# Two-layer transformer with sparse attentions, memory cross-attention and gated feed-forward

A Trainium2 kernel in raw Bass, and a series of changes to it. Each change is traced through the code, then its result is given.

Each of two layers streams 69 weight units through a ring of three buffers: SP loads a unit into `raw`, ACT rounds it into `w_hi`, Pool subtracts to get `w_lo`, and PE multiplies high and low parts in three matmuls per product. ACT and DVE share the evacuation of PSUM, the norms, the gates and the softmax, while PE does the transposes and matmuls in eight PSUM banks. Large SBUF regions such as `Y`, `R` and `W` are reused under several names as the layer advances. Order comes mostly from semaphores wrapped in `Signal`, whose `at(l, n)` gives the count for event n of layer l, and from `link`, which makes an engine wait for its own last instruction. After the loop SP waits on `h_done` and stores `h` to `out`.

## The inputs

The reference program's inputs, by name, type and shape:

~~~text
x: float32 [1, 512, 1024]
mem: float32 [1, 256, 1024]
positions: int32 [1, 512]
norm_mix_pre: float32 [2, 1024]
norm_mix_post: float32 [2, 1024]
w_in: float32 [2, 1024, 2840]
w_out: float32 [2, 1024, 1024]
cmp_pe_k: float32 [2, 32, 64]
cmp_pe_v: float32 [2, 32, 64]
cmp_wk1: float32 [2, 2048, 256]
cmp_wk2: float32 [2, 256, 64]
cmp_wv1: float32 [2, 2048, 256]
cmp_wv2: float32 [2, 256, 64]
norm_x_pre: float32 [2, 1024]
norm_x_post: float32 [2, 1024]
norm_mem: float32 [2, 1024]
x_wq: float32 [2, 1024, 1024]
x_wk: float32 [2, 1024, 1024]
x_wv: float32 [2, 1024, 1024]
x_wo: float32 [2, 1024, 1024]
norm_ffn_pre: float32 [2, 1024]
norm_ffn_post: float32 [2, 1024]
ffn_w_up: float32 [2, 1024, 5632]
ffn_conv_w: float32 [2, 3, 2816]
ffn_conv_b: float32 [2, 2816]
ffn_w_down: float32 [2, 2816, 1024]
~~~

## The kernel

This version passes the check below. Parts that the changes do not touch are left out, as marked.

~~~python
import numpy as np
import concourse.bass as bass
from concourse import mybir
from contextlib import ExitStack
F32 = mybir.dt.float32
F32R = mybir.dt.float32r
I32 = mybir.dt.int32
ACT = mybir.ActivationFunctionType
ALU = mybir.AluOpType
AX = mybir.AxisListType
P = 128
D = 1024
S = 512
T = S // P
KD = D // P
DEPTH = 2
HD = 64
NPROJ = 2840
FF = 2816
NF = FF // P
MEM = 256
EPS = 1e-6
NEG = -1e30
NCMP = 31
CMPP = 32
MQ, MK, MV = 0, 256, 512
NQ, NKC, NVC, NKS, NVS, NKW, NVW = 768, 1280, 1408, 1536, 1664, 1792, 1920
NG, SQ, SK, SV = 2048, 2072, 2328, 2584
RING = 3
UW = 2048
U_IN, U_CMP, U_OUT, U_XK, U_XV, U_XQ, U_XO, U_UP, U_DOWN = 0, 12, 16, 20, 24, 28, 32, 36, 58
UNITS = 69
assert UNITS % RING == 0
IN_W = [512] * 5 + [280]
ITEMS = [(h, "moba") for h in range(4)] + [(4 + h, k) for h in range(8) for k in ("cmp", "sel", "win")]
NI = T * len(ITEMS)
SB_OFF = [0, 512, 896, 1152]
SB_W = [512, 384, 256, 128]
SB_ALL = 1280
def item_keys(i):
    return CMPP if ITEMS[i % len(ITEMS)][1] == "cmp" else P * (i // len(ITEMS) + 1)
def item_rows(i):
    return CMPP if ITEMS[i % len(ITEMS)][1] == "cmp" else P
def item_width(i):
    return P if ITEMS[i % len(ITEMS)][1] == "cmp" else P * (i // len(ITEMS) + 1)
def blk_bank(b):
    return b if b < 4 else (4, 5, 6, 7, 0, 1)[(b - 4) % 6]
def row_broadcast(vec, l):
    return vec[l].unsqueeze(0).broadcast_to([P, vec.shape[1]])
class Signal:
    def __init__(self, sem, per_layer, start=0):
        self.sem, self.per_layer, self.start, self.seen = sem, per_layer, start, 0
    def at(self, l, n):
        return l * self.per_layer + (n + self.start)
def build(nc, x, mem, positions, norm_mix_pre, norm_mix_post, w_in, w_out, cmp_pe_k, cmp_pe_v,
# ... lines 56 to 59 left out
    with ctx:
        place = [(nc.sbuf_base + 63) // 64 * 64]
        def region(nbytes):
            at = place[0]
            place[0] += (nbytes + 31) // 32 * 32
            assert place[0] <= nc.sbuf_usable_end, place
            return at
        def view(name, shape, dt, offset):
            return nc.alloc_sbuf_tensor_at(name, shape, dt, offset=offset)
        def new(name, shape, dt=F32):
            return view(name, shape, dt, region(int(np.prod(shape[1:])) * 4))
# ... lines 71 to 74 left out
        X = region(2 * KD * S * 4)
# ... lines 76 to 79 left out
        Y = region(T * NPROJ * 4)
        proj = view("proj", [P, T, NPROJ], F32, Y)
        m_hi = view("m_hi", [P, KD, MEM], F32R, Y)
        m_lo = view("m_lo", [P, KD, MEM], F32R, Y + 8192)
        xqT = view("xqT", [P, KD, S], F32, Y + 16384)
        xkT = view("xkT", [P, KD, MEM], F32, Y + 32768)
        gain_row = view("gain_row", [P, D], F32, Y + 40960)
        gT = view("gT", [P, NF, S], F32, Y)
        R = region(T * D * 4)
        rows = view("rows", [P, T, D], F32, R)
        rope_tmp = view("rope_tmp", [P, 4, T * 64], F32, R)
        twice = view("twice", [P, T, 4, 2, HD], F32, R + 4096)
        xb = view("xb", [P, 16 * 62], F32, R)
        xb_hi = view("xb_hi", [P, 16 * 62], F32R, R + 3968)
        xb_lo = view("xb_lo", [P, 16 * 62], F32R, R + 7936)
        w2 = view("w2", [P, 2, 2, HD], F32, R + 11904)
        cg = view("cg", [P, 2, 256], F32, R + 12928)
        cgT = view("cgT", [P, 2, 62], F32, R + 14976)
        kc_rows = view("kc_rows", [32, 2, HD], F32, R + 15488)
        rope_tmp2 = view("rope_tmp2", [32, 4, 16], F32, R + 16000)
        vec_rows = view("vec_rows", [P, 2, P], F32, R + 8192)
        vec_a, vec_b = vec_rows[:, 0, :], vec_rows[:, 1, :]
        M = region(2 * D * 4)
        mem_rows = view("mem_rows", [P, 2, D], F32, M)
        xv = view("xv", [P, 2, D], F32, M)
        gain_row_ffn = view("gain_row_ffn", [P, D], F32, M)
        W = region(6 * S * 4)
        prob = view("prob", [P, 3, S], F32, W)
        probT = view("probT", [P, 3, S], F32, W + 3 * S * 4)
        sb_sp = view("sb_sp", [P, SB_ALL], F32, W)
        sb_tmp = view("sb_tmp", [P, SB_ALL], F32, W + SB_ALL * 4)
        xprob = view("xprob", [P, 2, MEM], F32, W)
        xprobT = view("xprobT", [P, 2, 2, S], F32, W + 4096)
        conv = view("conv", [P, 3, S], F32, W)
        gel = view("gel", [P, 3, S], F32, W + 3 * S * 4)
        stage = view("stage", [P, 5, P], F32, W)
        ident = new("ident", [P, P])
        ident_r = new("ident_r", [P, P], F32R)
        causal = new("causal", [P, P], F32R)
# ... lines 119 to 122 left out
        cmp_mask = new("cmp_mask", [P, T, CMPP], F32R)
        cmp_valid = new("cmp_valid", [P, T])
        vecs = new("vecs", [P, 152])
        sums = new("sums", [P, 40])
        est = new("est", [P, 40])
        rstd = new("rstd", [P, 40])
# ... lines 129 to 142 left out
        banks = ctx.enter_context(nc.psum_tensor("banks", [P, 8 * 512], F32))
        def bank(b, n=512, at=0, rows_=P):
            return banks[0:rows_, b * 512 + at:b * 512 + at + n]
        signals = {}
        def signal(name, per_layer, start=0):
            s = Signal(ctx.enter_context(nc.semaphore(name)), per_layer, start)
            signals[name] = s
            return s
        def plain(name):
            return ctx.enter_context(nc.semaphore(name))
        pro_x, pro_pos, pro_const, pro_rope, pro_dve, pro_act, pro_pool = (
            plain(n) for n in ("pro_x", "pro_pos", "pro_const", "pro_rope", "pro_dve", "pro_act", "pro_pool"))
        stored = plain("stored")
        dve_chain, act_chain = plain("dve_chain"), plain("act_chain")
        raw_landed = [plain(f"raw_landed{i}") for i in range(RING)]
        hi_made = signal("hi_made", UNITS)
        lo_made = signal("lo_made", UNITS, RING)
        unit_used = signal("unit_used", UNITS, RING)
        vecs_landed = signal("vecs_landed", 128)
        w2_landed = signal("w2_landed", 32)
        mem_landed = signal("mem_landed", 16)
        gain_landed = [signal(f"gain_landed{i}", 16) for i in range(3)]
        vecs_T = signal("vecs_T", 2)
        vecs_ready = signal("vecs_ready", 2)
        pre_est = signal("pre_est", 12)
        post_est = signal("post_est", 12)
        mem_est = signal("mem_est", 2)
        mem_normed = signal("mem_normed", 2)
        h_done = signal("h_done", 12)
        rows_done = signal("rows_done", 12)
        aT_psum = signal("aT_psum", 32)
        aT_hi = signal("aT_hi", 32)
        aT_lo = signal("aT_lo", 32)
        mT_psum = signal("mT_psum", KD)
        mT_hi = signal("mT_hi", KD)
        mT_lo = signal("mT_lo", KD)
        proj_psum = signal("proj_psum", 18)
        proj_act = signal("proj_act", 12)
        proj_dve = signal("proj_dve", 12)
        roped = signal("roped", 4)
        gated = signal("gated", 1)
        blk_psum = signal("blk_psum", 18)
        blk_act = signal("blk_act", 7)
# ... lines 186 to 188 left out
        cgT_psum = signal("cgT_psum", 2)
        cgT_ready = signal("cgT_ready", 2)
        cmp2_psum = signal("cmp2_psum", 2)
        kc_roped = signal("kc_roped", 1)
# ... lines 193 to 233 left out
        def inc(ins, s):
            made[id(s)] = made.get(id(s), 0) + 1
            return ins.then_inc(s.sem, 1)
        def unit_source(l, u):
            if u < U_CMP:
                c, kh = divmod(u, 2)
                return w_in[l].rearrange("(k p) n -> p k n", p=P)[:, 4 * kh:4 * kh + 4, 512 * c:512 * c + IN_W[c]]
            if u < U_OUT:
                w = (cmp_wk1, cmp_wv1)[(u - U_CMP) // 2]
                kh = (u - U_CMP) % 2
                return w[l].rearrange("(k p) n -> p k n", p=P)[:, 8 * kh:8 * kh + 8, :]
            for w, first, last in ((w_out, U_OUT, U_XK), (x_wv, U_XV, U_XQ), (x_wo, U_XO, U_UP), (ffn_w_down, U_DOWN, UNITS)):
                if first <= u < last:
                    k = 2 * (u - first)
                    return w[l].rearrange("(k p) n -> p k n", p=P)[:, k:k + 2, :]
            for w, first, last in ((x_wk, U_XK, U_XV), (x_wq, U_XQ, U_XO)):
                if first <= u < last:
                    m = 256 * (u - first)
                    return w[l].rearrange("(k p) n -> p k n", p=P)[:, :, m:m + 256]
            m = 256 * ((u - U_UP) // 2) + FF * ((u - U_UP) % 2)
            return ffn_w_up[l].rearrange("(k p) n -> p k n", p=P)[:, :, m:m + 256]
        def unit_view(buf, u):
            if u < U_CMP:
                n = IN_W[u // 2]
                return buf[:, u % RING, 0:4 * n].rearrange("p (k n) -> p k n", k=4)
            two = U_OUT <= u < U_XK or U_XV <= u < U_XQ or U_XO <= u < U_UP or u >= U_DOWN
            return buf[:, u % RING, :].rearrange("p (k n) -> p k n", k=2 if two else 8)
        def unit_width(u):
            return 4 * IN_W[u // 2] if u < U_CMP else UW
        def wait_unit(eng, l, u):
            eng.wait_ge(unit_used.sem, unit_used.at(l, u + 1))
        def wait_proj(eng, l, c, t):
            if t < 3:
                eng.wait_ge(proj_psum.sem, proj_psum.at(l, 3 * c + t + 1))
            else:
                wait_unit(eng, l, U_IN + 2 * c + 1)
        def wait_out(eng, l, post, t):
            if t < 3:
                eng.wait_ge(out_psum.sem, out_psum.at(l, 3 * post + t + 1))
            else:
                wait_unit(eng, l, (U_XK, U_UP, UNITS)[post] - 1)
        def wait_xv(eng, l, b):
            if b < 3:
                eng.wait_ge(xv_psum.sem, xv_psum.at(l, b + 1))
            else:
                wait_unit(eng, l, U_XQ - 1)
        def wait_cols(eng, l, done, n, u, m):
            if m == 0:
                eng.wait_ge(done.sem, done.at(l, n + 1))
            else:
                wait_unit(eng, l, u)
        def proj_parts(c, t):
            b = c % 2 * 4 + t
            pairs = proj[:, t, NQ:NQ + 512].rearrange("p (m g d) -> p g m d", g=2, d=HD)
            if c == 1:
                return [(bank(b, 256), proj[:, t, MV:MV + 256]),
                        (bank(b, 256, 256).rearrange("p (m d) -> p m d", d=HD), pairs[:, 0])]
            if c == 2:
                return [(bank(b, 256).rearrange("p (m d) -> p m d", d=HD), pairs[:, 1]),
                        (bank(b, 256, 256).rearrange("p (m d) -> p m d", d=HD).unsqueeze(2).broadcast_to([P, 4, 2, HD]),
                         twice[:, t])]
            return [(bank(b, IN_W[c]), proj[:, t, 512 * c:512 * c + IN_W[c]])]
        block = ctx.enter_context(nc.Block())
        @block.sync
        def _(sp):
            sp.dma_start(h[:], x[0].rearrange("(t p) d -> p t d", p=P)).then_inc(pro_x, 16)
            with sp.Fori(0, DEPTH) as l:
                for u in range(UNITS):
                    sp.wait_ge(lo_made.sem, l * UNITS + (u + 1))
                    sp.dma_start(unit_view(raw, u), unit_source(l, u)).then_inc(raw_landed[u % RING], 16)
            sp.wait_ge(h_done.sem, DEPTH * 12)
            sp.dma_start(out[0].rearrange("(t p) d -> p t d", p=P), h[:]).then_inc(stored, 16)
            sp.wait_ge(stored, 16)
        @block.gpsimd
        def _(pool):
            def link(ins, n):
                ins.then_inc(pro_pool, 1)
                pool.wait_ge(pro_pool, n)
            link(pool.memset(stage[:, 0:4, :], 0.0), 1)
            pool.memset(vec_rows[:], 0.0).then_inc(pro_pool, 1)
            pool.memset(ident[:], 0.0).then_inc(pro_pool, 1)
            pool.memset(strict_mul[:], 1.0).then_inc(pro_pool, 1)
            pool.memset(neg_tri[:], -1.0).then_inc(pro_pool, 1)
            pool.memset(neg_ones[:], -1.0).then_inc(pro_pool, 1)
            pool.memset(kcT[:], 0.0).then_inc(pro_pool, 1)
            link(pool.memset(cmp_valid[:], 1.0), 8)
            pool.affine_select(out=ident[:], in_=ident[:], compare_op=ALU.not_equal, fill=1.0, base=0,
                               pattern=[[-1, P]], channel_multiplier=1).then_inc(pro_pool, 1)
            pool.affine_select(out=stage[:, 1, :], in_=stage[:, 1, :], compare_op=ALU.is_ge, fill=NEG, base=0,
                               pattern=[[-1, P]], channel_multiplier=1).then_inc(pro_pool, 1)
            pool.affine_select(out=stage[:, 2, :], in_=stage[:, 2, :], compare_op=ALU.is_ge, fill=NEG, base=-1,
                               pattern=[[1, P]], channel_multiplier=-1).then_inc(pro_pool, 1)
            pool.affine_select(out=stage[:, 3, :].rearrange("p (t j) -> p t j", t=T),
                               in_=stage[:, 3, :].rearrange("p (t j) -> p t j", t=T),
                               compare_op=ALU.is_ge, fill=NEG, base=-31,
                               pattern=[[P, T], [-16, CMPP]], channel_multiplier=1).then_inc(pro_pool, 1)
            pool.affine_select(out=strict_mul[:], in_=strict_mul[:], compare_op=ALU.is_ge, fill=0.0, base=-1,
                               pattern=[[1, P]], channel_multiplier=-1).then_inc(pro_pool, 1)
            pool.affine_select(out=neg_tri[:], in_=neg_tri[:], compare_op=ALU.is_ge, fill=0.0, base=0,
                               pattern=[[-1, P]], channel_multiplier=1).then_inc(pro_pool, 1)
            link(pool.affine_select(out=cmp_valid[:], in_=cmp_valid[:], compare_op=ALU.is_ge, fill=0.0, base=-31,
                                    pattern=[[P, T]], channel_multiplier=1), 15)
            pool.tensor_copy(ident_r[:], ident[:]).then_inc(pro_pool, 1)
            pool.tensor_copy(causal[:], stage[:, 1, :]).then_inc(pro_pool, 1)
            pool.tensor_copy(strictT[:], stage[:, 2, :]).then_inc(pro_pool, 1)
            pool.tensor_copy(cmp_mask[:].rearrange("p t j -> p (t j)"), stage[:, 3, :]).then_inc(pro_pool, 1)
            pool.wait_ge(pro_pool, 19)
            pool.memset(nt[:, 0:1], 0.0).then_inc(lo_made.sem, RING)
            pool.memset(nt[:, 1:2], 0.0).then_inc(unit_used.sem, RING)
            pool.memset(den[:], 0.0).then_inc(pro_const, 1)
            with pool.Fori(0, DEPTH) as l:
                for u in range(UNITS):
                    n = unit_width(u)
                    pool.wait_ge(hi_made.sem, hi_made.at(l, u + 1))
                    inc(pool.tensor_tensor(w_lo[:, u % RING, 0:n], raw[:, u % RING, 0:n],
                                           w_hi[:, u % RING, 0:n].bitcast(F32), ALU.subtract), lo_made)
        @block.scalar
        def _(act):
            count = [0]
            def link(ins):
                count[0] += 1
                ins.then_inc(act_chain, 1)
                act.wait_ge(act_chain, count[0])
            def rms_estimate(src, junk, c, done):
                link(act.activation(junk, src, ACT.Square, accum_out=sums[:, c:c + 1]))
                link(act.activation(est[:, c:c + 1], sums[:, c:c + 1], ACT.Ln, scale=1.0 / D, bias=eps_t[:]))
                inc(act.activation(est[:, c:c + 1], est[:, c:c + 1], ACT.Exp, scale=-0.5), done)
            act.dma_start(pos_i[:, 0:4], positions.rearrange("b (t p) -> p (b t)", p=P), allow_slow_non_contiguous=True).then_inc(pro_pos, 16)
            act.wait_ge(pro_dve, 1)
            act.dma_start(pos_i[0:NCMP, 4:5],
                          positions[:, 16:S].rearrange("b (j c) -> (b j) c", c=16)[:, 15:16], allow_slow_non_contiguous=True).then_inc(pro_pos, 16)
            act.wait_ge(pro_rope, 1)
            act.activation(sin_t[:].rearrange("p a b -> p (a b)"), ang[:, 0, :], ACT.Sin).then_inc(pro_act, 1)
            act.activation(cos_t[:].rearrange("p a b -> p (a b)"), ang[:, 1, :], ACT.Sin).then_inc(pro_act, 1)
            act.wait_ge(pro_act, 2)
            act.wait_ge(pro_x, 16)
            act.wait_ge(pro_const, 1)
            act.preload_act_table_set("natural_log_exp_and_others")
            with act.Fori(0, DEPTH) as l:
                next_unit = [0]
                def cast_to(n):
                    while next_unit[0] < min(n, UNITS):
                        u = next_unit[0]
                        w = unit_width(u)
                        act.wait_ge(raw_landed[u % RING], l * (16 * UNITS // RING) + 16 * (u // RING + 1))
                        act.wait_ge(unit_used.sem, l * UNITS + (u + 1))
                        inc(act.activation(w_hi[:, u % RING, 0:w], raw[:, u % RING, 0:w], ACT.Copy), hi_made)
                        next_unit[0] += 1
                def hi_parts(inst, gain):
                    for k in range(KD):
                        act.wait_ge(aT_psum.sem, aT_psum.at(l, KD * inst + k + 1))
                        scale = vecs[:, gain + k:gain + k + 1] if gain is not None else 1.0
                        inc(act.activation(a_hi[:, k, :], bank(4 + k % 4), ACT.Copy, scale=scale), aT_hi)
                def post_and_pre(post, pre, casts=(0, 0, 0, 0, 0)):
                    for t in range(T + 1):
# ... lines 389 to 392 left out
                        if pre is not None and t:
                            act.wait_ge(h_done.sem, h_done.at(l, T * post + t))
                            rms_estimate(h[:, t - 1, :], rows[:, t - 1, :], T * pre + t - 1, pre_est)
                act.wait_ge(h_done.sem, h_done.at(l, 0))
                g = 0
                for vec in (norm_mix_pre, norm_x_pre, norm_mem, norm_ffn_pre):
                    act.dma_start(vec_a[g:g + 8, :], vec[l].rearrange("(k p) -> k p", p=P)).then_inc(vecs_landed.sem, 16)
                    g += 8
                for vec in (cmp_pe_k, cmp_pe_v):
                    act.dma_start(vec_a[g:g + 16, :], vec[l].rearrange("(q a) d -> q (a d)", a=2)).then_inc(vecs_landed.sem, 16)
                    g += 16
                act.dma_start(vec_b[0:66, :], ffn_conv_w[l].rearrange("w (f p) -> (w f) p", p=P)).then_inc(vecs_landed.sem, 16)
                act.dma_start(vec_b[66:88, :], ffn_conv_b[l].rearrange("(f p) -> f p", p=P)).then_inc(vecs_landed.sem, 16)
                act.dma_start(mem_rows[:], mem[0].rearrange("(t p) d -> p t d", p=P)).then_inc(mem_landed.sem, 16)
                cast_to(2)
                act.wait_ge(vecs_ready.sem, vecs_ready.at(l, 2))
                for t in range(T):
                    rms_estimate(h[:, t, :], rows[:, t, :], t, pre_est)
                hi_parts(0, 0)
                for c in range(6):
                    cast_to(2 * c + 4)
                    for t in (0, 1):
                        wait_proj(act, l, c, t)
                        for src, dst in proj_parts(c, t):
                            ins = act.activation(dst, src, ACT.Copy)
                        inc(ins, proj_act)
                act.wait_ge(proj_act.sem, proj_act.at(l, 12))
                act.wait_ge(proj_dve.sem, proj_dve.at(l, 12))
                inc(act.activation(gates[:], proj[:, :, NG:NG + 24], ACT.Exp, scale=-1.0), gated)
                act.wait_ge(blk_psum.sem, blk_psum.at(l, 4))
                for i, w in enumerate((cmp_wk2, cmp_wv2)):
                    act.dma_start(w2[:, i], w[l].rearrange("(c p) n -> p c n", p=P)).then_inc(w2_landed.sem, 16)
                for b in range(4, 18, 2):
                    act.wait_ge(blk_psum.sem, blk_psum.at(l, b + 1))
                    i = b - 4
                    dst = qT[:, i, :] if i < 8 else kT[:, i - 8, :]
                    inc(act.activation(dst, bank(blk_bank(b)), ACT.Copy, scale=HD ** -0.5 if i < 8 else 1.0), blk_act)
                for i in range(2):
                    cast_to(U_CMP + 2 + 2 * i + 2)
                    wait_unit(act, l, U_CMP + 2 * i + 1)
                    inc(act.activation(cg[0:62, i, :], bank(4 + i, 256, 0, 62), ACT.Gelu_apprx_tanh), cmp_gelu)
                cast_to(U_OUT + 3)
                act.preload_act_table_set("natural_log_exp_and_others")
                act.wait_ge(mem_landed.sem, mem_landed.at(l, 16))
                for t in range(2):
                    if t == 0:
                        act.wait_ge(kcT_ready.sem, kcT_ready.at(l, 1))
                    rms_estimate(mem_rows[:, t, :], rows[:, t, :], 32 + t, mem_est)
                for hh in range(4):
                    act.wait_ge(sb_z.sem, sb_z.at(l, hh + 1))
                    if hh:
                        act.wait_ge(sb_pv.sem, sb_pv.at(l, hh))
                    for k in range(T):
                        ins = act.activation(sb_tmp[:, SB_OFF[k]:SB_OFF[k] + SB_W[k]], bank(k, SB_W[k]), ACT.Abs)
                    link(ins)
                    link(act.activation(sb_tmp[:], sb_tmp[:], ACT.Exp, scale=-1.0))
                    inc(act.activation(sb_tmp[:], sb_tmp[:], ACT.Ln, bias=1.0), sb_l)
# ... lines 450 to 490 left out
                def copy_xT(i):
                    act.wait_ge(xpT_psum.sem, xpT_psum.at(l, i + 1))
                    if i // 4 >= 2:
                        act.wait_ge(xo_psum.sem, xo_psum.at(l, 2 * (i // 4 - 1)))
                    inc(act.activation(xprobT[:, i // 4 % 2, :, P * (i % 4):P * (i % 4) + P],
                                       bank(2 + i % 2, MEM).rearrange("p (m q) -> p m q", m=2), ACT.Copy), xpT_ready)
                def hi_o(j):
                    act.wait_ge(xo_psum.sem, xo_psum.at(l, j + 1))
                    inc(act.activation(a_hi[:, j, :], bank(4 + j % 4), ACT.Copy), xo_hi)
# ... lines 500 to 512 left out
                hi_o(7)
                act.wait_ge(xo_psum.sem, xo_psum.at(l, 8))
                act.dma_start(gain_row_ffn[:], row_broadcast(norm_ffn_post, l)).then_inc(gain_landed[2].sem, 16)
                cast_to(U_XO + 5)
                post_and_pre(1, 2, (0, U_UP + 2, U_UP + 2, U_UP + 3, U_UP + 3))
                hi_parts(3, 24)
                for f in range(NF):
                    if f % 2 == 0:
                        cast_to(U_UP + f + 4)
                    act.wait_ge(conved.sem, conved.at(l, f + 1))
                    if f >= 3:
                        act.wait_ge(gT_done.sem, gT_done.at(l, f - 2))
                    inc(act.activation(gel[:, f % 3, :], conv[:, f % 3, :], ACT.Gelu_apprx_tanh,
                                       bias=vecs[:, 130 + f:131 + f]), gelued)
                act.preload_act_table_set("natural_log_exp_and_others")
                for i in range(11):
                    act.wait_ge(gT_done.sem, gT_done.at(l, 2 * i + 2))
                    act.wait_ge(unit_used.sem, unit_used.at(l, U_DOWN if i < 4 else U_DOWN + i - 3))
                    inc(act.activation(a_hi[:, 2 * i % 8:2 * i % 8 + 2, :], gT[:, 2 * i:2 * i + 2, :], ACT.Copy), g_hi)
                    cast_to(U_DOWN + i + 3)
                post_and_pre(2, None)
                act.sem_clear(act_chain)
                count[0] = 0
        @block.vector
        def _(dve):
            count = [0]
            def link(ins):
                count[0] += 1
                ins.then_inc(dve_chain, 1)
                dve.wait_ge(dve_chain, count[0])
# ... lines 543 to 567 left out
            def newton(c):
                link(dve.tensor_scalar(sums[:, c:c + 1], sums[:, c:c + 1], -0.5 / D, -0.5 * EPS, ALU.mult, ALU.add))
                link(dve.scalar_tensor_tensor(rstd[:, c:c + 1], est[:, c:c + 1], sums[:, c:c + 1], est[:, c:c + 1], ALU.mult, ALU.mult))
                link(dve.scalar_tensor_tensor(rstd[:, c:c + 1], rstd[:, c:c + 1], 1.5, est[:, c:c + 1], ALU.add, ALU.mult))
            def rope(dst, cs, sn, tmp):
                x1, x2 = dst[..., 0:8], dst[..., 8:16]
                dve.tensor_tensor(tmp[0], x1, cs, ALU.mult)
                dve.tensor_tensor(tmp[1], x2, sn, ALU.mult)
                dve.tensor_tensor(tmp[2], x2, cs, ALU.mult)
                link(dve.tensor_tensor(tmp[3], x1, sn, ALU.mult))
                dve.tensor_tensor(x1, tmp[0], tmp[1], ALU.subtract)
                return dve.tensor_tensor(x2, tmp[2], tmp[3], ALU.add)
            dve.sem_clear(dve_chain)
            count[0] = 0
            with dve.Fori(0, DEPTH) as l:
                for i, (v, n) in enumerate(((vec_a, 64), (vec_b, 88))):
                    dve.wait_ge(vecs_T.sem, vecs_T.at(l, i + 1))
                    inc(dve.tensor_copy(vecs[:, 64 * i:64 * i + n], bank(i, n)), vecs_ready)
                def pre_norm(pre, t):
                    dve.wait_ge(pre_est.sem, pre_est.at(l, T * pre + t + 1))
                    newton(T * pre + t)
                    inc(dve.tensor_scalar(rows[:, t, :], h[:, t, :], rstd[:, T * pre + t:T * pre + t + 1], None, ALU.mult), rows_done)
                def lo_parts(inst, gain):
                    for k in range(KD):
                        dve.wait_ge(aT_hi.sem, aT_hi.at(l, KD * inst + k + 1))
                        if gain is None:
                            ins = dve.tensor_tensor(a_lo[:, k, :], bank(4 + k % 4), a_hi[:, k, :].bitcast(F32), ALU.subtract)
                        else:
                            ins = dve.scalar_tensor_tensor(a_lo[:, k, :], bank(4 + k % 4), vecs[:, gain + k:gain + k + 1],
                                                           a_hi[:, k, :].bitcast(F32), ALU.mult, ALU.subtract)
                        inc(ins, aT_lo)
                def post_and_pre(post, pre, gain):
                    dve.wait_ge(gain_landed[post].sem, gain_landed[post].at(l, 16))
                    for t in range(T + 1):
                        if t < T:
# ... lines 603 to 605 left out
                            link(dve.scalar_tensor_tensor(rows[:, t, :], banks[:, 1024 * t:1024 * t + 1024], rstd[:, c:c + 1],
                                                          gain[:], ALU.mult, ALU.mult))
                            inc(dve.tensor_tensor(h[:, t, :], h[:, t, :], rows[:, t, :], ALU.add), h_done)
                        if pre is not None and t:
                            pre_norm(pre, t - 1)
# ... lines 611 to 613 left out
                def rope_heads(col, n, table_heads):
                    dve.wait_ge(proj_act.sem, proj_act.at(l, 2 * ((col + 64 * n - 1) // 512) + 2))
                    dst = proj[:, :, col:col + 64 * n].rearrange("p t (m d) -> p t m d", d=HD)
                    shape = [P, T, n, 8]
# ... lines 618 to 653 left out
                    link(dve.tensor_copy(xb_hi[:], xb[:]))
                    inc(dve.tensor_tensor(xb_lo[:], xb[:], xb_hi[:].bitcast(F32), ALU.subtract), xb_ready)
                    if i == 0:
                        for b in range(5, 18, 2):
                            dve.wait_ge(blk_psum.sem, blk_psum.at(l, b + 1))
                            j = b - 4
                            if j < 8:
                                inc(dve.tensor_scalar(qT[:, j, :], bank(blk_bank(b)), HD ** -0.5, None, ALU.mult), blk_dve)
                            else:
                                inc(dve.tensor_copy(kT[:, j - 8, :], bank(blk_bank(b))), blk_dve)
                for i in range(2):
                    dve.wait_ge(cgT_psum.sem, cgT_psum.at(l, i + 1))
                    if i:
                        dve.wait_ge(cmp2_psum.sem, cmp2_psum.at(l, 1))
                    inc(dve.tensor_copy(cgT[:], bank(6, 256).rearrange("p (c j) -> p c j", c=2)[:, :, 0:62]), cgT_ready)
                    dve.wait_ge(cmp2_psum.sem, cmp2_psum.at(l, i + 1))
                    src = bank(7, 128, 0, NCMP).rearrange("p (g d) -> p g d", g=2)
                    if i == 0:
                        link(dve.tensor_copy(kc_rows[0:NCMP], src))
                        shape = [NCMP, 2, 8]
                        cs = cos_t[0:NCMP, 4:5, :].broadcast_to(shape)
                        sn = sin_t[0:NCMP, 4:5, :].broadcast_to(shape)
                        tmp = [rope_tmp2[0:NCMP, i, :].rearrange("p (g d) -> p g d", g=2) for i in range(4)]
                        inc(rope(kc_rows[0:NCMP], cs, sn, tmp), kc_roped)
                    else:
                        inc(dve.tensor_copy(vc_rows[0:NCMP], src), vc_ready)
                dve.wait_ge(kcT_psum.sem, kcT_psum.at(l, 1))
                inc(dve.tensor_copy(kcT[:, 0:NCMP], bank(6, NCMP)), kcT_ready)
                for t in range(2):
# ... lines 683 to 695 left out
                def scale(i):
# ... lines 697 to 703 left out
                    else:
                        c = 3 * (head - 4) + ("cmp", "sel", "win").index(kind)
                        if kind == "cmp":
                            link(dve.tensor_tensor(r, r, cmp_valid[:, t:t + 1], ALU.mult))
                        ins = dve.tensor_scalar(prob[:, i % 3, 0:n], prob[:, i % 3, 0:n], r, gates[:, t, c:c + 1], ALU.mult, ALU.mult)
                    inc(ins, scaled)
                def copy_T(i):
                    if i % 2:
                        n, r = item_width(i), item_rows(i)
                        dve.wait_ge(pT_psum.sem, pT_psum.at(l, i + 1))
                        if i >= 3:
                            dve.wait_ge(pv.sem, pv.at(l, i - 2))
                        inc(dve.tensor_copy(probT[0:r, i % 3, 0:n], bank(3 + i % 3, n, 0, r)), pT_dve)
                def o_copy(t):
                    dve.wait_ge(pv.sem, pv.at(l, len(ITEMS) * (t + 1)))
                    inc(dve.tensor_copy(rows[:, t, 0:768], banks[:, 6 * 512:6 * 512 + 768]), o_rows)
# ... lines 720 to 745 left out
                def xscale(i):
                    dve.wait_ge(xexped.sem, xexped.at(l, i + 1))
                    r = rden[:, i % 8:i % 8 + 1]
                    link(dve.reciprocal(r, den[:, i % 8:i % 8 + 1]))
                    inc(dve.tensor_scalar(xprob[:, i % 2, :], xprob[:, i % 2, :], r, None, ALU.mult), xscaled)
                def lo_o(j):
                    dve.wait_ge(xo_hi.sem, xo_hi.at(l, j + 1))
                    inc(dve.tensor_tensor(a_lo[:, j, :], bank(4 + j % 4), a_hi[:, j, :].bitcast(F32), ALU.subtract), xo_lo)
# ... lines 754 to 766 left out
                def gate(f):
                    dve.wait_ge(gelued.sem, gelued.at(l, f + 1))
                    jp, b = divmod(f, 2)
                    wait_cols(dve, l, up_psum, 2 * jp + 1, U_UP + 2 * jp + 1, b)
                    inc(dve.tensor_tensor(gT[:, f, :], gel[:, f % 3, :], bank(jp % 2 * 4 + 2 + b), ALU.mult), gT_done)
# ... lines 772 to 793 left out
        def _(pe):
            pe.wait_ge(pro_const, 1)
            def three(dst, st_hi, st_lo, mv_hi, mv_lo, first, last):
                pe.matmul(dst, st_lo, mv_hi, start=first, stop=False)
                pe.matmul(dst, st_hi, mv_lo, start=False, stop=False)
                return pe.matmul(dst, st_hi, mv_hi, start=False, stop=last)
            with pe.Fori(0, DEPTH) as l:
                def unit(u):
                    pe.wait_ge(lo_made.sem, lo_made.at(l, u + 1))
                    return unit_view(w_hi, u), unit_view(w_lo, u)
                def transpose_rows(inst):
                    for k in range(KD):
                        if k >= 4:
                            pe.wait_ge(aT_lo.sem, aT_lo.at(l, KD * inst + k - 3))
                        for t in range(T):
                            ins = pe.transpose(bank(4 + k % 4, P, P * t), rows[:, t, P * k:P * k + P], ident[:])
                        inc(ins, aT_psum)
                def rows_gemm(first, n_units, post, ready):
# ... lines 812 to 814 left out
                        for t in range(T):
                            for n in range(2):
                                for k in range(2):
                                    a = (2 * i + k) % KD
                                    st = slice(P * t, P * t + P)
                                    ins = three(bank(2 * t + n), a_hi[:, a, st], a_lo[:, a, st],
                                                hi[:, k, 512 * n:512 * n + 512], lo[:, k, 512 * n:512 * n + 512],
                                                i == 0 and k == 0, i == n_units - 1 and k == 1)
                            if i == n_units - 1 and t < T - 1:
                                inc(ins, out_psum)
                        inc(ins, unit_used)
                pe.wait_ge(vecs_landed.sem, vecs_landed.at(l, 128))
                pe.wait_ge(h_done.sem, h_done.at(l, 0))
                for i, (v, n) in enumerate(((vec_a, 64), (vec_b, 88))):
                    inc(pe.transpose(bank(i, P), v, ident[:]), vecs_T)
                pe.wait_ge(rows_done.sem, rows_done.at(l, 4))
                transpose_rows(0)
                for c in range(6):
                    for kh in range(2):
                        u = U_IN + 2 * c + kh
                        hi, lo = unit(u)
                        for t in range(T):
                            if c >= 2 and kh == 0:
                                done = proj_act if t < 2 else proj_dve
                                pe.wait_ge(done.sem, done.at(l, 2 * (c - 2) + t % 2 + 1))
                            for k in range(4):
                                if c == 0 and t == 0 or c == 1 and kh == 0 and t == 0 and k == 0:
                                    pe.wait_ge(aT_lo.sem, aT_lo.at(l, 4 * kh + k + 1 if c == 0 else KD))
                                a = 4 * kh + k
# ... lines 844 to 848 left out
                        inc(ins, unit_used)
                pe.wait_ge(proj_act.sem, proj_act.at(l, 12))
                pe.wait_ge(proj_dve.sem, proj_dve.at(l, 12))
                pe.wait_ge(roped.sem, roped.at(l, 4))
                pairs_q = [MQ, MQ + P, NQ, NQ + P, NQ + 2 * P, NQ + 3 * P, SQ, SQ + P]
                pairs_k = [MK, MK + P, SK, SK + P]
                for b, col in enumerate([None] * 4 + pairs_q + pairs_k + [NKS, NKW]):
# ... lines 856 to 860 left out
                    for t in range(T):
                        src = twice[:, t, b].rearrange("p a d -> p (a d)") if b < 4 else proj[:, t, col:col + P]
                        ins = pe.transpose(bank(blk_bank(b), P, P * t), src, ident[:])
                    inc(ins, blk_psum)
                pe.wait_ge(blk_act.sem, blk_act.at(l, 7))
# ... lines 866 to 869 left out
                        u = U_CMP + 2 * i + kh
                        hi, lo = unit(u)
                        for k in range(8):
                            q = 8 * kh + k
                            st = slice(62 * q, 62 * q + 62)
                            ins = three(bank(4 + i, 256, 0, 62), xb_hi[:, st], xb_lo[:, st], hi[:, k, :], lo[:, k, :],
                                        q == 0, q == 15)
                        inc(ins, unit_used)
                pe.wait_ge(w2_landed.sem, w2_landed.at(l, 32))
                for i in range(2):
                    pe.wait_ge(cmp_gelu.sem, cmp_gelu.at(l, i + 1))
                    if i:
                        pe.wait_ge(cgT_ready.sem, cgT_ready.at(l, 1))
                    for c in range(2):
                        ins = pe.transpose(bank(6, P, P * c), cg[:, i, P * c:P * c + P], ident[:])
                    inc(ins, cgT_psum)
                    pe.wait_ge(cgT_ready.sem, cgT_ready.at(l, i + 1))
                    if i:
                        pe.wait_ge(kc_roped.sem, kc_roped.at(l, 1))
                    for g in range(2):
                        for c in range(2):
                            ins = pe.matmul(bank(7, HD, HD * g, NCMP), cgT[:, c, NCMP * g:NCMP * g + NCMP], w2[:, i, c, :],
                                            start=c == 0, stop=c == 1)
                    inc(ins, cmp2_psum)
                inc(pe.transpose(bank(6, NCMP), kc_rows[0:NCMP].rearrange("p g d -> p (g d)"), ident[0:NCMP, 0:NCMP]), kcT_psum)
                pe.wait_ge(vc_ready.sem, vc_ready.at(l, 1))
                pe.wait_ge(kcT_ready.sem, kcT_ready.at(l, 1))
                for hh in range(4):
                    b0, pair = 64 * (hh % 2), hh // 2
# ... lines 899 to 936 left out
                def transposes(i):
# ... lines 938 to 943 left out
                    if kind == "cmp":
                        ins = pe.transpose(bank(3 + i % 3, P, 0, CMPP), prob[:, i % 3, 0:CMPP], ident[:])
                    else:
                        for k in range(t + 1):
                            ins = pe.transpose(bank(3 + i % 3, P, P * k), prob[:, i % 3, P * k:P * k + P], ident[:])
                    inc(ins, pT_psum)
                def values(i):
# ... lines 951 to 975 left out
                for k in range(KD):
                    for t in range(2):
                        ins = pe.transpose(bank(k // 2, P, k % 2 * MEM + P * t), mem_rows[:, t, P * k:P * k + P], ident[:])
                    inc(ins, mT_psum)
                pe.wait_ge(mT_lo.sem, mT_lo.at(l, KD))
                rows_gemm(U_OUT, 4, 0, lambda i: pe.wait_ge(aT_lo.sem, aT_lo.at(l, 16)) if i == 0 else None)
                for u in range(4):
                    pe.wait_ge(h_done.sem, h_done.at(l, u // 2 + 1))
                    hi, lo = unit(U_XK + u)
                    for m in range(2):
# ... lines 986 to 988 left out
                    inc(ins, unit_used)
                pe.wait_ge(h_done.sem, h_done.at(l, 4))
                for u in range(4):
                    hi, lo = unit(U_XV + u)
# ... lines 993 to 1004 left out
                def cols_gemm(u, b, done):
                    hi, lo = unit(u)
                    for m in range(2):
                        for k in range(KD):
                            mm = slice(P * m, P * m + P)
                            ins = three(bank(b + m), hi[:, k, mm], lo[:, k, mm], a_hi[:, k, :], a_lo[:, k, :], k == 0, k == KD - 1)
                        inc(ins, (done, unit_used)[m])
# ... lines 1012 to 1026 left out
                def xtransposes(i):
# ... lines 1028 to 1030 left out
                    for m in range(2):
                        ins = pe.transpose(bank(2 + i % 2, P, P * m), xprob[:, i % 2, P * m:P * m + P], ident[:])
                    inc(ins, xpT_psum)
                def xvalues(head):
# ... lines 1035 to 1066 left out
_INS = ["x", "mem", "positions", "norm_mix_pre", "norm_mix_post", "w_in", "w_out", "cmp_pe_k", "cmp_pe_v",
# ... lines 1068 to 1070 left out
def kernel(**inputs):
# ... lines 1072 to 1075 left out
    for name in _INS:
        a = np.ascontiguousarray(inputs[name])
        arrays["in_" + name] = a
        args.append(nc.dram_tensor("in_" + name, a.shape, mybir.dt.from_np(a.dtype), kind="ExternalInput").ap())
    out = nc.dram_tensor("out_dram", (1, S, D), F32, kind="ExternalOutput").ap()
# ... lines 1081 to 1084 left out
~~~

## The check

Each version is built for the chip and then run in the instruction-level simulator with its race detector on. The run must end, and the outputs must be finite and agree with the reference within bounds. A version can fail by a data race (a PSUM bank conflict among them), a semaphore race, a deadlock, NaN or inf, wrong values, a read of memory that it has not written, or a refusal by the build. The simulator fills memory that was never written with NaN and refuses most reads of bytes that still belong to an earlier tile.

## Change 1, to the kernel above

~~~diff
--- before.py
+++ after.py
@@ -93,12 +93,12 @@
         xb_hi = view("xb_hi", [P, 16 * 62], F32R, R + 3968)
         xb_lo = view("xb_lo", [P, 16 * 62], F32R, R + 7936)
         w2 = view("w2", [P, 2, 2, HD], F32, R + 11904)
-        cg = view("cg", [P, 2, 256], F32, R + 12928)
+        cg = view("cg", [64, 2, 256], F32, R + 12928)
         cgT = view("cgT", [P, 2, 62], F32, R + 14976)
         kc_rows = view("kc_rows", [32, 2, HD], F32, R + 15488)
         rope_tmp2 = view("rope_tmp2", [32, 4, 16], F32, R + 16000)
-        vec_rows = view("vec_rows", [P, 2, P], F32, R + 8192)
-        vec_a, vec_b = vec_rows[:, 0, :], vec_rows[:, 1, :]
+        vec_a = view("vec_a", [64, P], F32, R)
+        vec_b = view("vec_b", [88, P], F32, R + 512)
         M = region(2 * D * 4)
         mem_rows = view("mem_rows", [P, 2, D], F32, M)
         xv = view("xv", [P, 2, D], F32, M)
@@ -310,13 +310,12 @@
                 ins.then_inc(pro_pool, 1)
                 pool.wait_ge(pro_pool, n)
             link(pool.memset(stage[:, 0:4, :], 0.0), 1)
-            pool.memset(vec_rows[:], 0.0).then_inc(pro_pool, 1)
             pool.memset(ident[:], 0.0).then_inc(pro_pool, 1)
             pool.memset(strict_mul[:], 1.0).then_inc(pro_pool, 1)
             pool.memset(neg_tri[:], -1.0).then_inc(pro_pool, 1)
             pool.memset(neg_ones[:], -1.0).then_inc(pro_pool, 1)
             pool.memset(kcT[:], 0.0).then_inc(pro_pool, 1)
-            link(pool.memset(cmp_valid[:], 1.0), 8)
+            link(pool.memset(cmp_valid[:], 1.0), 7)
             pool.affine_select(out=ident[:], in_=ident[:], compare_op=ALU.not_equal, fill=1.0, base=0,
                                pattern=[[-1, P]], channel_multiplier=1).then_inc(pro_pool, 1)
             pool.affine_select(out=stage[:, 1, :], in_=stage[:, 1, :], compare_op=ALU.is_ge, fill=NEG, base=0,
@@ -332,12 +331,12 @@
             pool.affine_select(out=neg_tri[:], in_=neg_tri[:], compare_op=ALU.is_ge, fill=0.0, base=0,
                                pattern=[[-1, P]], channel_multiplier=1).then_inc(pro_pool, 1)
             link(pool.affine_select(out=cmp_valid[:], in_=cmp_valid[:], compare_op=ALU.is_ge, fill=0.0, base=-31,
-                                    pattern=[[P, T]], channel_multiplier=1), 15)
+                                    pattern=[[P, T]], channel_multiplier=1), 14)
             pool.tensor_copy(ident_r[:], ident[:]).then_inc(pro_pool, 1)
             pool.tensor_copy(causal[:], stage[:, 1, :]).then_inc(pro_pool, 1)
             pool.tensor_copy(strictT[:], stage[:, 2, :]).then_inc(pro_pool, 1)
             pool.tensor_copy(cmp_mask[:].rearrange("p t j -> p (t j)"), stage[:, 3, :]).then_inc(pro_pool, 1)
-            pool.wait_ge(pro_pool, 19)
+            pool.wait_ge(pro_pool, 18)
             pool.memset(nt[:, 0:1], 0.0).then_inc(lo_made.sem, RING)
             pool.memset(nt[:, 1:2], 0.0).then_inc(unit_used.sem, RING)
             pool.memset(den[:], 0.0).then_inc(pro_const, 1)
@@ -368,7 +367,6 @@
             act.wait_ge(pro_act, 2)
             act.wait_ge(pro_x, 16)
             act.wait_ge(pro_const, 1)
-            act.preload_act_table_set("natural_log_exp_and_others")
             with act.Fori(0, DEPTH) as l:
                 next_unit = [0]
                 def cast_to(n):
@@ -416,7 +414,6 @@
                         for src, dst in proj_parts(c, t):
                             ins = act.activation(dst, src, ACT.Copy)
                         inc(ins, proj_act)
-                act.wait_ge(proj_act.sem, proj_act.at(l, 12))
                 act.wait_ge(proj_dve.sem, proj_dve.at(l, 12))
                 inc(act.activation(gates[:], proj[:, :, NG:NG + 24], ACT.Exp, scale=-1.0), gated)
                 act.wait_ge(blk_psum.sem, blk_psum.at(l, 4))
@@ -432,7 +429,6 @@
                     wait_unit(act, l, U_CMP + 2 * i + 1)
                     inc(act.activation(cg[0:62, i, :], bank(4 + i, 256, 0, 62), ACT.Gelu_apprx_tanh), cmp_gelu)
                 cast_to(U_OUT + 3)
-                act.preload_act_table_set("natural_log_exp_and_others")
                 act.wait_ge(mem_landed.sem, mem_landed.at(l, 16))
                 for t in range(2):
                     if t == 0:
@@ -524,7 +520,6 @@
                         act.wait_ge(gT_done.sem, gT_done.at(l, f - 2))
                     inc(act.activation(gel[:, f % 3, :], conv[:, f % 3, :], ACT.Gelu_apprx_tanh,
                                        bias=vecs[:, 130 + f:131 + f]), gelued)
-                act.preload_act_table_set("natural_log_exp_and_others")
                 for i in range(11):
                     act.wait_ge(gT_done.sem, gT_done.at(l, 2 * i + 2))
                     act.wait_ge(unit_used.sem, unit_used.at(l, U_DOWN if i < 4 else U_DOWN + i - 3))
@@ -665,7 +660,7 @@
                     dve.wait_ge(cgT_psum.sem, cgT_psum.at(l, i + 1))
                     if i:
                         dve.wait_ge(cmp2_psum.sem, cmp2_psum.at(l, 1))
-                    inc(dve.tensor_copy(cgT[:], bank(6, 256).rearrange("p (c j) -> p c j", c=2)[:, :, 0:62]), cgT_ready)
+                    inc(dve.tensor_copy(cgT[:], bank(6, 124).rearrange("p (c j) -> p c j", c=2)), cgT_ready)
                     dve.wait_ge(cmp2_psum.sem, cmp2_psum.at(l, i + 1))
                     src = bank(7, 128, 0, NCMP).rearrange("p (g d) -> p g d", g=2)
                     if i == 0:
@@ -826,7 +821,7 @@
                 pe.wait_ge(vecs_landed.sem, vecs_landed.at(l, 128))
                 pe.wait_ge(h_done.sem, h_done.at(l, 0))
                 for i, (v, n) in enumerate(((vec_a, 64), (vec_b, 88))):
-                    inc(pe.transpose(bank(i, P), v, ident[:]), vecs_T)
+                    inc(pe.transpose(bank(i, n), v[:], ident[0:n, 0:n]), vecs_T)
                 pe.wait_ge(rows_done.sem, rows_done.at(l, 4))
                 transpose_rows(0)
                 for c in range(6):
@@ -881,7 +876,7 @@
                     if i:
                         pe.wait_ge(cgT_ready.sem, cgT_ready.at(l, 1))
                     for c in range(2):
-                        ins = pe.transpose(bank(6, P, P * c), cg[:, i, P * c:P * c + P], ident[:])
+                        ins = pe.transpose(bank(6, 62, 62 * c), cg[0:62, i, P * c:P * c + P], ident[0:62, 0:62])
                     inc(ins, cgT_psum)
                     pe.wait_ge(cgT_ready.sem, cgT_ready.at(l, i + 1))
                     if i:
~~~

The change shrinks `cg`, moves `vec_a` and `vec_b` to the start of `R` without zeroing, uses partial-identity transposes, and removes table preloads and one `proj_act` wait. Two things are to be checked: whether ACT's own copies into `proj` are ordered before the `Exp` into `gates` reads them, and whether `vec_a` and `vec_b` are fully written and stay intact until their transposes read them.

With c = 4, `proj_parts` gives columns 2048 to 2559 of `proj`, and ACT copies them for t = 0 and 1. `NG` is 2048, so the `Exp` over `proj[:, :, NG:NG + 24]` reads ACT's own output. The wait left in front of it, `act.wait_ge(proj_dve.sem, proj_dve.at(l, 12))`, counts DVE's copies. Behind those stand PE's c = 5 matmuls, whose `proj_act` waits, `2 * (c - 2) + t % 2 + 1`, are 7 and 8: ACT's c = 3 copies. Counts 9 and 10, the c = 4 copies, reach ACT through no wait. The Trainium skill (VectorE: DVE Perf Modes) treats a same-engine read after write as needing a semaphore. Five ACT instructions lie between the t = 0 copy and the `Exp`, but the race detector credits no distance.

`vec_a` gets 4 × 8 + 2 × 16 = 64 rows and `vec_b` 66 + 22 = 88, exactly the n partitions transposed. ACT's next write to `rows` follows `vecs_ready.at(l, 2)`, and layer 1's loads follow `h_done` 12. That place holds; the unordered read of `proj` is a data race.

Verdict: it fails with a data race.

Result: the version failed with a data race.

~~~text
RaceCondition: Single-core race (core 0)
READ(proj_57) without proper synchronization with prior op WRITE(proj_57) which is Activation instruction #58, but this READ is only synchronized with Activation instructions through #57.
Prior Instruction I-1160 : ACT Activation wait:S[proj_psum]>=R[Activation_tmp_1157] out=[dt.float32@proj_57_set+2048:[[11360, 128], [1, 512]]] in=[dt.float32@banks_set:[[4096, 128], [1, 512]], 0, 1, 0] func=ActivationFunctionType.Copy  update:S[proj_act]++1
Current Instruction I-1188 : ACT Activation wait:S[proj_dve]>=R[Activation_tmp_1185] out=[dt.float32@gates_108_set:[[96, 128], [1, 96]]] in=[dt.float32@proj_57_set+2048:[[11360, 128], [2840, 4], [1, 24]], 0, -1, 0] func=ActivationFunctionType.Exp  update:S[gated]++1
~~~

## Change 2, to the kernel above

~~~diff
--- before.py
+++ after.py
@@ -168,7 +168,7 @@
         post_est = signal("post_est", 12)
         mem_est = signal("mem_est", 2)
         mem_normed = signal("mem_normed", 2)
-        h_done = signal("h_done", 12)
+        h_done = signal("h_done", 12, 1)
         rows_done = signal("rows_done", 12)
         aT_psum = signal("aT_psum", 32)
         aT_hi = signal("aT_hi", 32)
@@ -579,6 +579,7 @@
                 return dve.tensor_tensor(x2, tmp[2], tmp[3], ALU.add)
             dve.sem_clear(dve_chain)
             count[0] = 0
+            dve.memset(sums[:], 0.0).then_inc(h_done.sem, 1)
             with dve.Fori(0, DEPTH) as l:
                 for i, (v, n) in enumerate(((vec_a, 64), (vec_b, 88))):
                     dve.wait_ge(vecs_T.sem, vecs_T.at(l, i + 1))
~~~

The change gives `h_done` a start of 1 and adds a DVE memset of `sums` before the loop that supplies that increment. Two things are to be checked: whether the memset of `sums` finishes before ACT's first `accum_out` write there, and whether SP's wait for `DEPTH * 12` on `h_done` holds the store of `h` until the last addition is complete.

With start 1, `h_done.at(0, 0)` is 0 × 12 + (0 + 1) = 1. ACT's loop opens with `act.wait_ge(h_done.sem, h_done.at(l, 0))`, so in layer 0 it needs one increment. The memset stands before DVE's loop and carries that increment itself, and an increment attached to an engine instruction fires when the instruction completes. ACT's first `accum_out=sums[:, c:c + 1]`, in `rms_estimate`, comes after this wait, so the memset of `sums` is finished by then.

The increments total 1 + 2 × 12 = 25, while SP still waits for `DEPTH * 12`, which is 24. Before the last post-norm of layer 1 the count is 1 + 12 + 8 = 21; its four additions, t = 0 to 3, make it 22, 23, 24 and 25. SP passes after t = 2. Its store reads `h[:]`, all four row blocks, while DVE's `dve.tensor_tensor(h[:, t, :], h[:, t, :], rows[:, t, :], ALU.add)` for t = 3 has yet to write `h[:, 3, :]`. `sp.wait_ge(stored, 16)` holds SP only, so the DMA read and the DVE write are unordered, and the last block can leave without its final term.

Verdict: it fails with a data race.

Result: the version failed with a data race.

~~~text
RaceCondition: Single-core race (core 0)
WRITE(h_52) without proper synchronization with prior op READ(h_52) that updates stored to 16, but this WRITE only waited on stored >= 0. The prior op is SDMA packets on HWDGE queue of SP (qSPDynamicHW) engines 0,1,2,3,4,5,6,7,8,9,10,11,12,13,14,15 (#139 on engine 0).
Prior Instruction I-621 :  SP DMACopy wait:S[h_done]>=24 out=[dt.float32@out_dram_set:[[1024, 128], [131072, 4], [1, 1024]]] in=[dt.float32@h_52_set:[[4096, 128], [1024, 4], [1, 1024]]] queue=qSPDynamicHW mode=Copy oob_is_err=True cce_op=AluOpType.bypass single_packet=False ant_dge_precooked=True  update:S[stored]+=16
[cut]
~~~

## Change 3, to the kernel above

~~~diff
--- before.py
+++ after.py
@@ -337,7 +337,7 @@
             pool.tensor_copy(causal[:], stage[:, 1, :]).then_inc(pro_pool, 1)
             pool.tensor_copy(strictT[:], stage[:, 2, :]).then_inc(pro_pool, 1)
             pool.tensor_copy(cmp_mask[:].rearrange("p t j -> p (t j)"), stage[:, 3, :]).then_inc(pro_pool, 1)
-            pool.wait_ge(pro_pool, 19)
+            pool.wait_ge(pro_pool, 18)
             pool.memset(nt[:, 0:1], 0.0).then_inc(lo_made.sem, RING)
             pool.memset(nt[:, 1:2], 0.0).then_inc(unit_used.sem, RING)
             pool.memset(den[:], 0.0).then_inc(pro_const, 1)
@@ -368,7 +368,6 @@
             act.wait_ge(pro_act, 2)
             act.wait_ge(pro_x, 16)
             act.wait_ge(pro_const, 1)
-            act.preload_act_table_set("natural_log_exp_and_others")
             with act.Fori(0, DEPTH) as l:
                 next_unit = [0]
                 def cast_to(n):
~~~

The change lowers the last `pro_pool` wait from 19 to 18 and removes the table-set preload before ACT's loop. Two things are to be checked: whether the copy from `stage[:, 3, :]` into `cmp_mask` is ordered before every later read of `cmp_mask` and every reuse of `W`, and whether ACT's first functions in the loop run with a table set that contains them.

`pro_pool` receives 1 + 7 + 7 + 4 = 19 increments, and the nineteenth belongs to the copy into `cmp_mask`. The lowered wait sits on Pool's own queue and holds the three memsets of `nt` and `den` and Pool's loop behind them. The last of the memsets raises `pro_const`. By the Trainium skill (GPSIMD Engine Reference), a core starts the next Pool instruction when it has finished its share of the one before, and an instruction completes when all eight cores are done. The `den` memset therefore completes only after every core has finished the `cmp_mask` copy. PE and ACT wait for `pro_const` before their loops, and DVE's loop opens on `vecs_T`, which PE raises afterwards. Loop reads of `cmp_mask` and loop writes into `W` all lie behind that copy.

ACT's prologue uses `ACT.Sin`; the loop begins with `ACT.Copy`, then `Square`, `Ln` and `Exp`. The Trainium skill (ScalarE: Activation LUTs) puts copy in every set, and a compiler pass places a load before each activation that needs one. The removed preload set when a load happens and which set it brings, not whether a function finds its table.

Verdict: it passes the check.

Result: the version passed the check.

## Change 4, to the kernel above

~~~diff
--- before.py
+++ after.py
@@ -168,7 +168,7 @@
         post_est = signal("post_est", 12)
         mem_est = signal("mem_est", 2)
         mem_normed = signal("mem_normed", 2)
-        h_done = signal("h_done", 12)
+        h_done = signal("h_done", 12, 1)
         rows_done = signal("rows_done", 12)
         aT_psum = signal("aT_psum", 32)
         aT_hi = signal("aT_hi", 32)
@@ -301,7 +301,7 @@
                 for u in range(UNITS):
                     sp.wait_ge(lo_made.sem, l * UNITS + (u + 1))
                     sp.dma_start(unit_view(raw, u), unit_source(l, u)).then_inc(raw_landed[u % RING], 16)
-            sp.wait_ge(h_done.sem, DEPTH * 12)
+            sp.wait_ge(h_done.sem, h_done.at(DEPTH, 0))
             sp.dma_start(out[0].rearrange("(t p) d -> p t d", p=P), h[:]).then_inc(stored, 16)
             sp.wait_ge(stored, 16)
         @block.gpsimd
@@ -579,6 +579,7 @@
                 return dve.tensor_tensor(x2, tmp[2], tmp[3], ALU.add)
             dve.sem_clear(dve_chain)
             count[0] = 0
+            dve.memset(sums[:], 0.0).then_inc(h_done.sem, 1)
             with dve.Fori(0, DEPTH) as l:
                 for i, (v, n) in enumerate(((vec_a, 64), (vec_b, 88))):
                     dve.wait_ge(vecs_T.sem, vecs_T.at(l, i + 1))
~~~

The change gives `h_done` a start of 1, supplies that increment by a DVE memset of `sums` before the loop, and writes SP's final wait as `h_done.at(DEPTH, 0)`. Two things are to be checked: whether every `h_done` wait counts the extra increment exactly once, and whether the memset of `sums` is ordered before ACT's first `accum_out` write there.

`at` returns `l * self.per_layer + (n + self.start)`, so start 1 adds one to each wait written through it. The memset stands before `dve.Fori(0, DEPTH)` and runs once: the counter is 1 on entry, 13 after layer 0's 12 additions and 25 after layer 1's. `h_done.at(l, 0)` is 1 and then 13. PE's `h_done.at(l, u // 2 + 1)` is 2 at l = 0, u = 0, met only by the t = 0 addition, which follows DVE's read of banks 0 and 1. `h_done.at(l, 4)` is 5 in layer 0, and SP's `h_done.at(DEPTH, 0)` is 2 × 12 + 1 = 25, the last addition to `h`. No circle arises, because the memset precedes DVE's first loop wait, on `vecs_T`.

ACT's loop starts with `act.wait_ge(h_done.sem, h_done.at(l, 0))`, which needs 1 in layer 0. The memset carries that first increment, and it fires on the memset's completion. `rms_estimate`, with its `accum_out=sums[:, c:c + 1]`, comes later in ACT's stream, so the zeros are written before any sum.

Verdict: it passes the check.

Result: the version passed the check.
